# A change to a kernel

A Trainium2 kernel in raw Bass. Each change is traced through the code before it is run; then its result is given, and at the end why.

## The inputs

From the reference program:

~~~python
D_MODEL = 1024
BATCH = 1
SEQ = 2048
DEPTH = 1
DEC_BATCH = 8
DEC_SEQ = 8
PAST_LEN = 8192
PAGE_SIZE = 128
HEAD_DIM = 64
H_A = 8
Q_LORA = 384
KV_LORA = 256
QK_NOPE = 64
QK_ROPE = 32
V_HEAD = 64
H_B = 4
DILATED_PATTERNS = ((128, 1), (512, 4), (2048, 16))
WIN_MAX = 2048
ROT_DIM = HEAD_DIM // 4
H_C = 4
N_MEM = 256
MIX_A = H_A * V_HEAD
MIX_B = H_B * HEAD_DIM
MIX_C = H_C * HEAD_DIM
MIX_WIDTH = MIX_A + MIX_B + MIX_C
ROPE_THETA = 500000.0
EPS = 1e-6
Q_BLOCK = 128
ATT_SCALE = HEAD_DIM ** -0.5
MLA_SCALE = (QK_NOPE + QK_ROPE) ** -0.5
PROJ_SIZES = (Q_LORA, KV_LORA, QK_ROPE, MIX_B, MIX_B, MIX_B, MIX_C, MIX_WIDTH)
D_PROJ = sum(PROJ_SIZES)
SPLIT_POINTS = tuple(int(c) for c in np.cumsum(PROJ_SIZES)[:-1])
kernel_name = 'hymba_mla_dilated_memxattn_decode_step'
_drawn_inputs = setup_inputs
def setup_inputs(seed: int = 0) -> dict:
    key = jax.random.key(seed)
    ks = jax.random.split(key, 21)
    n_pages = PAST_LEN // PAGE_SIZE
    n_used = DEC_BATCH * n_pages
    n_pool = n_used + n_used // 4
    buf_len = min(WIN_MAX, PAST_LEN)
    def normal(k, shape, scale=1.0):
        return jax.random.normal(k, shape, jnp.float32) * scale
    def gain(k, n):
        return 1.0 + normal(k, (DEPTH, n), 0.01)
    page_table = jax.random.permutation(ks[5], n_pool)[:n_used].reshape(DEC_BATCH, n_pages).astype(jnp.int32)
    return {
        'x_prompt': normal(ks[0], (BATCH, SEQ, D_MODEL)),
        'x_sample': normal(ks[1], (DEC_BATCH, DEC_SEQ, D_MODEL)),
        'mem_prompt': normal(ks[2], (BATCH, N_MEM, D_MODEL)),
        'cache_ckv': normal(ks[3], (DEPTH, n_pool, PAGE_SIZE, KV_LORA)),
        'cache_krope': normal(ks[4], (DEPTH, n_pool, PAGE_SIZE, QK_ROPE)),
        'page_table': page_table,
        'cache_win_k': normal(ks[6], (DEPTH, DEC_BATCH, buf_len, H_B, HEAD_DIM)),
        'cache_win_v': normal(ks[7], (DEPTH, DEC_BATCH, buf_len, H_B, HEAD_DIM)),
        'cache_mem_k': normal(ks[8], (DEPTH, DEC_BATCH, N_MEM, H_C, HEAD_DIM)),
        'cache_mem_v': normal(ks[9], (DEPTH, DEC_BATCH, N_MEM, H_C, HEAD_DIM)),
        'norm_in': gain(ks[10], D_MODEL),
        'w_in': normal(ks[11], (DEPTH, D_MODEL, D_PROJ), D_MODEL ** -0.5),
        'q_a_norm': gain(ks[12], Q_LORA),
        'w_uq': normal(ks[13], (DEPTH, Q_LORA, H_A, QK_NOPE + QK_ROPE), Q_LORA ** -0.5),
        'kv_a_norm': gain(ks[14], KV_LORA),
        'w_uk': normal(ks[15], (DEPTH, KV_LORA, H_A, QK_NOPE), KV_LORA ** -0.5),
        'w_uv': normal(ks[16], (DEPTH, KV_LORA, H_A, V_HEAD), KV_LORA ** -0.5),
        'mem_norm': gain(ks[17], D_MODEL),
        'w_mem_kv': normal(ks[18], (DEPTH, D_MODEL, 2 * MIX_C), D_MODEL ** -0.5),
        'w_out': normal(ks[19], (DEPTH, MIX_WIDTH, D_MODEL), MIX_WIDTH ** -0.5),
        'norm_final': 1.0 + normal(ks[20], (D_MODEL,), 0.01),
    }
def setup_inputs(seed=0):
    import zlib
    import numpy as np
    out = dict(_drawn_inputs(seed))
    spreads = {}
    factors = {'cache_ckv': 7.248,
     'cache_krope': 8.0,
     'norm_in': 5.728,
     'q_a_norm': 8.0,
     'kv_a_norm': 5.792,
     'mem_norm': 5.769,
     'norm_final': 5.872}
    for name, (base, spread) in spreads.items():
        noise = np.random.default_rng([zlib.crc32(name.encode()), seed]).standard_normal(out[name].shape)
        drawn = base * np.exp(spread * noise) if base else spread * noise
        out[name] = jnp.asarray(drawn.astype(out[name].dtype))
    for name, factor in factors.items():
        out[name] = (out[name] * factor).astype(out[name].dtype)
    return out
~~~

## The kernel

This version passes the check below. Parts that the changes do not touch are left out, as marked.

~~~python
from contextlib import ExitStack
import numpy as np
import concourse.bass as bass
from concourse import mybir
F32 = mybir.dt.float32
F32R = mybir.dt.float32r
I32 = mybir.dt.int32
ALU = mybir.AluOpType
ACT = mybir.ActivationFunctionType
AXX = mybir.AxisListType.X
P = 128
D = 1024
DK = D // P
SEQ = 2048
NT_PROMPT = SEQ // P
DEC_B, DEC_T = 8, 8
NS = DEC_B * DEC_T
NT = NT_PROMPT + 1
TOK = NT * P
H_A, NOPE, ROPE, VH = 8, 64, 32, 64
QL, KVL = 384, 256
H_B, H_C, HD = 4, 4, 64
ROT = HD // 4
NMEM = 256
MIX_A = H_A * VH
# ... lines 26 to 32 left out
CHUNKS = [(0, QL + ROPE), (QL + ROPE, KVL + 256), (QL + ROPE + KVL + 256, 512), (QL + ROPE + KVL + 256 + 512, 256)]
W_COLS = sum(n for _, n in CHUNKS)
NC = len(CHUNKS)
FB_CQ, FB_CKV, FB_QC, FB_KR, FB_QB, FB_KB, FB_N = 0, 3, 5, 7, 8, 10, 12
# ... lines 37 to 40 left out
    def sb(self, name, shape, dt=F32):
        return self.stack.enter_context(self.nc.sbuf_tensor(f"{self.prefix}_{name}", shape, dt, side=self.side))
    def ps(self, name, shape):
        return self.stack.enter_context(self.nc.psum_tensor(f"{self.prefix}_{name}", shape, F32))
    def sem(self, name):
        self.sems.append(self.nc.alloc_semaphore(f"{self.prefix}_{name}"))
        return self.sems[-1]
# ... lines 48 to 51 left out
def mm3(pe, out, lhs, rhs, start, stop):
    (lh, ll), (rh, rl) = lhs, rhs
    pe.matmul(out, lh, rh, start=start, stop=False)
    pe.matmul(out, lh, rl, start=False, stop=False)
    return pe.matmul(out, ll, rh, start=False, stop=stop)
def input_projection(nc, io, in_rms, mkT, mv):
    RAW = 3
    with ExitStack() as stack:
        b = Buffers(nc, stack, "proj")
        w_hi = b.sb("w_hi", [P, DK, W_COLS], F32R)
        w_lo = b.sb("w_lo", [P, DK, W_COLS], F32R)
        w_raw = b.sb("w_raw", [P, RAW, W_COLS])
        gain = b.sb("gain", [P, DK])
        kv_gain = b.sb("kv_gain", [P, KVL])
        q_gain = b.sb("q_gain", [P, QL])
        ident = b.sb("ident", [P, P])
        x_raw = b.sb("x_raw", [P, 2, DK, P])
        x_hi = b.sb("x_hi", [P, 2, DK, P], F32R)
        x_lo = b.sb("x_lo", [P, 2, DK, P], F32R)
        rows = b.sb("rows", [P, 2, D])
        rot = b.sb("rot", [P, 2, 48])
# ... lines 73 to 92 left out
        acc = b.ps("acc", [P, NC, 512])
        tr = b.ps("tr", [P, 2, 4, P])
        mem_acc = b.ps("mem_acc", [P, MT, 512])
        mem_loaded, mem_gained, mem_squared, mem_mean, mem_root, mem_inverse, mem_projected, mem_kept, mem_turned, mem_stored = (
# ... lines 97 to 103 stand in the diff
        proj_done, stats_done, v_done, sq_done, r_done = (
            b.sem(n) for n in ("proj_done", "stats_done", "v_done", "sq_done", "r_done"))
        act_evac, dve_evac, staging_free, rope_done = (
            b.sem(n) for n in ("act_evac", "dve_evac", "staging_free", "rope_done"))
        tr_done, tr_evac, featT_free, stored, featT_stored, chain = (
            b.sem(n) for n in ("tr_done", "tr_evac", "featT_free", "stored", "featT_stored", "chain"))
        CHAIN = 9
# ... lines 111 to 120 stand in the diff
                sp.dma_start(x_raw[:, u, :, :], io["xT"].rearrange("(k p) t -> p k t", p=P)[:, :, bass.ds(n * P, P)]).then_inc(x_loaded[u], 16)
# ... lines 122 to 132 stand in the diff
                t = bass.ds(n * P, P)
# ... lines 134 to 158 left out
        def _(pool):
            def store(n, u):
                t = bass.ds(n * P, P)
                dst = io["featT"].rearrange("(f p) t -> p f t", p=P)
# ... lines 163 to 171 left out
            pool.sem_inc(featT_free, 3)
            with pool.Fori(0, NT_PROMPT // 2) as i:
# ... lines 174 to 176 left out
        @block.scalar
# ... lines 178 to 184 stand in the diff
                act.activation(x_hi[:, u, :, :], x_raw[:, u, :, :], ACT.Copy).then_inc(x_high, 1)
            def tile(n, k, u, last=False):
                act.wait_ge(rows_loaded[u], k * 16 + 16)
                act.activation(rows[:, u, :], rows[:, u, :], ACT.Square, accum_out=ss[:, u, 0:1]).then_inc(rows_used, 1)
                act.wait_ge(proj_done, n * NC + 2 * NC + 1)
                act.activation(junk[:, 0:QL], acc[:, 0, 0:QL], ACT.Square, accum_out=ss[:, u, 1:2])
                act.wait_ge(proj_done, n * NC + 2 * NC + 2)
                act.activation(junk[:, QL:], acc[:, 1, 0:KVL], ACT.Square, accum_out=ss[:, u, 2:3]).then_inc(stats_done, 1)
                act.wait_ge(v_done, n + 1)
                act.activation(sq[:, u, 0:1], v[:, u, 0:1], ACT.Sqrt)
                act.activation(sq[:, u, 1:2], v[:, u, 1:2], ACT.Sqrt)
                act.activation(sq[:, u, 2:3], v[:, u, 2:3], ACT.Sqrt).then_inc(sq_done, 1)
                if not last:
                    split(n + 1, k if u == 0 else k + 1, 1 - u)
                act.wait_ge(r_done, n + 1)
                act.wait_ge(staging_free, n + 1)
                act.wait_ge(dve_evac, n * 2 + 3)
                act.activation(kr_in[:, u, :], acc[:, 0, QL:QL + ROPE], ACT.Copy, scale=r[:, u, 0:1]).then_inc(act_evac, 1)
                act.wait_ge(dve_evac, n * 2 + 4)
                act.activation(qkb[:, u, 0:H_B, :], acc[:, 1, KVL:].rearrange("p (h d) -> p h d", d=HD), ACT.Copy, scale=r[:, u, 0:1]).then_inc(act_evac, 1)
                act.wait_ge(proj_done, n * NC + 2 * NC + 3)
                act.activation(qkb[:, u, H_B:, :], acc[:, 2, 0:256].rearrange("p (h d) -> p h d", d=HD), ACT.Copy, scale=r[:, u, 0:1])
# ... lines 207 to 216 stand in the diff
            tile(NT_PROMPT, NT_PROMPT // 2, 0, last=True)
# ... lines 218 to 229 left out
        def _(dve):
# ... lines 231 to 234 left out
            def split(n, u):
                dve.wait_ge(x_high, n + 1)
                dve.tensor_tensor(x_lo[:, u, :, :], x_raw[:, u, :, :], x_hi[:, u, :, :].bitcast(F32), ALU.subtract).then_inc(x_low, 1)
            def tile(n, u, last=False):
# ... lines 239 to 275 left out
                for g in range(3):
# ... lines 277 to 281 left out
                        dve.tensor_copy(featT[:, g, 0:3, :], tr[:, f, 0:3, :]).then_inc(tr_evac, 1)
# ... lines 283 to 293 stand in the diff
            dve.wait_ge(mem_loaded, 64)
            for k in range(DK):
                dve.tensor_scalar(mem_w[:, k, :], mem_w[:, k, :], mem_gain[:, k:k + 1], None, ALU.mult).then_inc(mem_gained, 1)
            tile(NT_PROMPT, 0, last=True)
# ... lines 298 to 305 left out
        def _(pe):
            pe.sem_inc(proj_done, 2 * NC)
            def project(n, u, c):
                if c == 0:
                    pe.wait_ge(x_low, n + 3)
                pe.wait_ge(act_evac, n * NC + c + 1)
                if c < 2:
                    pe.wait_ge(dve_evac, n * 2 + c + 1)
                c0, width = CHUNKS[c]
                for k in range(DK):
                    mm = mm3(pe, acc[:, c, 0:width], (x_hi[:, u, k, :], x_lo[:, u, k, :]),
                             (w_hi[:, k, c0:c0 + width], w_lo[:, k, c0:c0 + width]), k == 0, k == DK - 1)
                mm.then_inc(proj_done, 1)
# ... lines 319 to 331 left out
            def tile(n, u):
                project(n, u, 0)
                project(n, u, 1)
                transposes(n - 1, 1 - u)
                project(n, u, 2)
                project(n, u, 3)
# ... lines 338 to 350 stand in the diff
            pe.wait_ge(mem_gained, DK)
# ... lines 352 to 361 left out
class LatentWeights:
    CH = 512
    QK, KK = QL // P, KVL // P
    QPARTS = [(slice(0, 4), slice(0, NOPE)), (slice(4, 6), slice(NOPE, NOPE + ROPE))]
    def __init__(self, b):
        QK, KK = self.QK, self.KK
        self.wq_raw = b.sb("wq_raw", [P, H_A, QK, P])
        self.wk_raw = b.sb("wk_raw", [P, KK, H_A, NOPE])
# ... lines 370 to 373 left out
        self.ckv_raw = b.sb("ckv_raw", [P, KK, self.CH])
        self.ckv_hi, self.ckv_lo = (b.sb(n, [P, KK, self.CH], F32R) for n in ("ckv_hi", "ckv_lo"))
        self.wv_loaded, self.wk_loaded, self.wq_loaded, self.ckv_loaded = (
            b.sem(n) for n in ("wv_loaded", "wk_loaded", "wq_loaded", "ckv_loaded"))
        self.wv_high, self.wk_high, self.wq_high, self.ckv_high = (b.sem(n) for n in ("wv_high", "wk_high", "wq_high", "ckv_high"))
# ... lines 379 to 385 stand in the diff
        kT = b.sb("kT", [P, 2, SEQ])
        xT = b.sb("xT", [P, 2, SEQ])
        mask = b.sb("mask", [P, 2 * P])
        zeros = b.sb("zeros", [P, 2 * P])
        ident = b.sb("ident", [P, P])
# ... lines 391 to 400 left out
        part = b.sb("part", [P, NBUF, 3, H_B])
# ... lines 402 to 407 left out
        turned = b.ps("turned", [P, 2, H_B, 2, HD])
        outs = b.ps("outs", [P, 4, P])
        back = b.ps("back", [P, 512])
        consts, loaded, x_first, x_rest = b.sem("consts"), b.sem("loaded"), b.sem("x_first"), b.sem("x_rest")
        staged, scores_done, masked, biased, exp_done = (
            b.sem(n) for n in ("staged", "scores_done", "masked", "biased", "exp_done"))
        turned_done, turned_act, turned_dve, out_done, out_kept, back_done, result_done, dropped, part_done = (
            b.sem(n) for n in ("turned_done", "turned_act", "turned_dve", "out_done", "out_kept", "back_done", "result_done", "dropped", "part_done"))
# ... lines 416 to 429 left out
        def run(eng, slot, drain, drain_first=False, unrolled=()):
            def front(s, q):
                slot(q, 0, q, s, SEGS[s], [j for j in range(drain + 1) if j <= q], True)
            def behind(s, q):
                slot(NT_PROMPT + q, NT_PROMPT // NBUF, q, s, SEGS[s], [j for j in range(drain + 1) if j > q], False)
            for s, seg in enumerate(SEGS):
                for q in range(NBUF):
                    if not drain_first:
                        front(s, q)
                    if s and q < drain:
                        behind(s - 1, q)
                    if drain_first:
                        front(s, q)
                if seg in unrolled:
                    for w in range(NBUF, NT_PROMPT):
                        slot(w, w // NBUF, w % NBUF, s, seg, list(range(drain + 1)), False)
                    continue
                with eng.Fori(1, NT_PROMPT // NBUF) as i:
                    for q in range(NBUF):
                        slot(i * NBUF + q, i, q, s, seg, list(range(drain + 1)), False)
            for q in range(drain):
                behind(len(SEGS) - 1, q)
# ... lines 452 to 465 left out
        def _(sp):
            blocks = lambda f: io["featT"].rearrange("(f p) t -> p f t", p=P)[:, f:f + 2, 0:SEQ]
            sp.dma_start(xT[:, :, 0:NBUF * P], blocks(FB_QC)[:, :, 0:NBUF * P]).then_inc(x_first, 16)
            sp.dma_start(ident[:], io["ident"]).then_inc(consts, 16)
            sp.dma_start(xT[:, :, NBUF * P:], blocks(FB_QC)[:, :, NBUF * P:]).then_inc(x_rest, 16)
            sp.dma_start(mask[:], io["band_tri"]).then_inc(loaded, 16)
# ... lines 472 to 483 stand in the diff
                        sp.wait_ge(out_done, s * NT_PROMPT + w - NBUF + 1)
# ... lines 485 to 494 left out
                    if seg == "d1":
                        sp.wait_ge(stored[q], (s * NBUF + i) * 16)
                        if first and q == 0:
                            for u in range(NBUF):
                                sp.wait_ge(stored[u], (s - 1) * NBUF * 16)
                        if first and q == NBUF - 1:
                            for u in range(NBUF):
# ... lines 502 to 507 stand in the diff
                    iv = i if q >= 3 else i - 1
                    sp.wait_ge(result_done, s * NT_PROMPT + v + 1)
                    if seg in ("d16", "d4"):
                        dst = io["pat16" if seg == "d16" else "pat4"]
                        sp.dma_start(token_rows(dst, seg, v, iv, u), rec[:, u, 0, :]).then_inc(stored[u], 16)
                    else:
                        c0 = MIX_A if seg == "d1" else MIX_A + 256
                        sp.dma_start(io["mix"][bass.ds(v * P, P), c0:c0 + 256], out[:, u, :]).then_inc(stored[u], 16)
# ... lines 516 to 522 stand in the diff
            def add_patterns(v, qv, s):
# ... lines 524 to 531 left out
            wk_raw, wk_hi, wk_lo = (w[:].rearrange(by) for w, by in (
                (ahead.wk_raw, "p k h n -> p k (h n)"), (ahead.wk_hi, "p k g n -> p k (g n)"), (ahead.wk_lo, "p k g n -> p k (g n)")))
            wv_raw = ahead.wv_raw[:].rearrange("p k h n -> p k (h n)")
            def split_ahead(step):
# ... lines 536 to 553 left out
                elif step < 6 + 2 * ahead.QK:
                    k, low = divmod(step - 6, 2)
                    for gs, ns in ahead.QPARTS:
                        raw, by = ahead.wq_raw[:, :, k, ns], "p g (h n) -> p (g h) n"
                        high, rest = (part[:, k, gs, :].rearrange(by, n=ns.stop - ns.start) for part in (ahead.wq_hi, ahead.wq_lo))
                        if low:
                            pool.wait_ge(ahead.wq_high, len(ahead.QPARTS) * (k + 1))
                            pool.tensor_tensor(rest, raw, high.bitcast(F32), ALU.subtract).then_inc(ahead.wq_low, 1)
                        else:
                            pool.wait_ge(ahead.wq_loaded, 16 * H_A)
                            pool.tensor_copy(high, raw).then_inc(ahead.wq_high, 1)
            def slot(w, i, q, s, seg, stages, first):
                if 0 in stages:
                    stage(w, i, q, s, seg, first)
                if seg == "mem" and 0 in stages and w >= 2:
                    split_ahead(w - 2)
                if 2 in stages and seg == "d1":
                    add_patterns(w - 2, (q - 2) % NBUF, s)
            def stage(w, i, q, s, seg, first):
                u = q % 2
# ... lines 574 to 576 left out
                src = xT if seg == "mem" else qT
# ... lines 578 to 584 stand in the diff
            run(pool, slot, 2, unrolled=("mem",))
        @block.tensor
        def _(pe):
            pe.wait_ge(consts, 16)
            def slot(w, i, q, s, seg, stages, first):
# ... lines 590 to 597 left out
                        keys = mkT[rows, h // 2, :] if seg == "mem" else k_tile[rows, u, h // 2, (2 - n) * P:]
# ... lines 599 to 612 left out
                                val = mv[:, j, h * HD:(h + 1) * HD] if seg == "mem" else v_tile[:, qv, j, h * HD:(h + 1) * HD]
# ... lines 614 to 639 left out
        def _(act):
            def slot(w, i, q, s, seg, stages, first):
# ... lines 642 to 668 left out
        def _(dve):
# ... lines 670 to 673 left out
            def slot(w, i, q, s, seg, stages, first):
                base = s * NT_PROMPT
                if 0 in stages:
                    n, u = blocks_of(seg, q, first), q % 2
                    dve.wait_ge(scores_done, base + w + 1)
                    if not (s == 0 and first and q < 2):
                        dve.wait_ge(turned_done, base + w - 1)
# ... lines 681 to 687 stand in the diff
                        m = dve.tensor_tensor_reduce(probs[:, u, h, (2 - n) * P:], scores[:, u, h % 2, h // 2, (2 - n) * P:],
# ... lines 689 to 734 left out
        rows = H_A * DEC_T
# ... lines 736 to 739 left out
        self.acc = b.sb("acc", [P, DEC_B, KVL])
        self.rows_of = b.sb("rows_of", [P, DEC_B * (PAST // (8 * PAGE))], I32)
def prompt_latent_projections(nc, io, val, sample, ahead):
    CH = 512
# ... lines 744 to 748 left out
    BANKS = 7
# ... lines 750 to 752 left out
    Q = H_A * DEC_T
    by_head = lambda ap: ap.rearrange("p s (h t) -> p h s t", t=DEC_T)
    QK, KK = QL // P, KVL // P
    with ExitStack() as stack:
        b = Buffers(nc, stack, "lat")
        wq_raw, wq_hi, wq_lo, wk_hi, wk_lo, wv_hi, wv_lo = ahead.wq_raw, ahead.wq_hi, ahead.wq_lo, ahead.wk_hi, ahead.wk_lo, ahead.wv_hi, ahead.wv_lo
# ... lines 759 to 778 left out
        ident = b.sb("ident", [P, P])
# ... lines 780 to 785 left out
        acc = b.ps("acc", [P, BANKS, CH])
# ... lines 787 to 1061 left out
def prompt_latent_attention(nc, io, val):
    SB = 4
    CH = SB * P
# ... lines 1065 to 1086 left out
        m, scored, turned = 0, 0.0, 0.0
# ... lines 1088 to 1119 left out
        ident = b.sb("ident", [P, P])
# ... lines 1121 to 1125 left out
        turned = b.ps("turned", [P, 2, 2, CH])
        outs = b.ps("outs", [P, 2, CH])
        consts, k_loaded, q_loaded0, q_loaded1 = (b.sem(n) for n in ("consts", "k_loaded", "q_loaded0", "q_loaded1"))
# ... lines 1129 to 1231 left out
            def turn(u, p):
                i = UNITS[u][1]
                r = ring_at["turn", u, p]
                if r == 0:
                    pe.wait_ge(consts, 16)
                pe.wait_ge(exp_done, SB * u + SB)
                slot_free(r)
                for kb in range(2):
                    at = 2 * p + kb
                    for j in range(max(0, at - SB * i) if i or at > 1 else 0, SB):
                        for lane in range(2):
                            rows = slice(64 * lane, 64 * lane + 64)
                            mm = pe.transpose(turned[:, r % 2, lane, (kb * SB + j) * 64:(kb * SB + j + 1) * 64],
                                              probs[i][rows, j, at * P:(at + 1) * P], ident[rows, rows])
                mm.then_inc(ring_done, 1)
# ... lines 1247 to 1389 left out
class LateWeights:
    PAGES_AHEAD = 5
    def __init__(self, b):
        self.ckv = b.sb("ckv", [P, self.PAGES_AHEAD, 8, KVL])
        self.gain = b.sb("gain", [P, DK])
# ... lines 1395 to 1397 left out
        self.junk, self.y, self.rows = spare[:, D:], self.raw[:, 0, :], self.raw[:, 1:3, :]
        self.gate_loaded, self.x_loaded = b.sem("gate_loaded"), b.sem("x_loaded")
def sample_attention(nc, io, sample, late):
    GK = 8 * PAGE
    NG = PAST // GK
    NP = DEC_B * NG
    Q = H_A * DEC_T
    W = H_B * DEC_T
    AHEAD = late.PAGES_AHEAD
# ... lines 1407 to 1409 left out
    ITEMS = []
# ... lines 1411 to 1420 left out
    N = len(ITEMS)
# ... lines 1422 to 1426 left out
    past_item = [n for n in range(N) if ITEMS[n][0] == "past"]
# ... lines 1428 to 1432 left out
    with ExitStack() as stack:
        b = Buffers(nc, stack, "dec")
        rows_of = sample.rows_of
        ident = b.sb("ident", [P, P])
        ident2 = b.sb("ident2", [P, Q])
        w_v = b.sb("w_v", [P, H_A * 2, VH])
# ... lines 1439 to 1445 left out
        q_lat, q_rot, nb, total, acc = sample.q_lat, sample.q_rot, sample.nb, sample.total, sample.acc
        shrink = b.sb("shrink", [P, NP])
        part = b.sb("part", [P, NP])
        swap = b.sb("swap", [P, P])
# ... lines 1450 to 1471 left out
        turned = b.ps("turned", [P, 4, 512])
# ... lines 1473 to 1478 left out
        ident_loaded, consts = b.sem("ident_loaded"), b.sem("consts")
        ckv_loaded = [b.sem(f"ckv_loaded{i}") for i in range(AHEAD)]
        kr_loaded = [b.sem(f"kr_loaded{i}") for i in range(AHEAD)]
        k_turned, k_act, k_dve, kr_turned = (b.sem(n) for n in ("k_turned", "k_act", "k_dve", "kr_turned"))
# ... lines 1483 to 1496 left out
        @block.sync
# ... lines 1498 to 1507 stand in the diff
            sp.wait_ge(ways_set, 3)
            for dst, name in ((ways, "win_mult"), (ways_mask, "win_mask")):
                sp.dma_start(dst[0:W, 0:512], io[name][:, 0:512]).then_inc(ways_loaded, 16)
                sp.dma_start(dst[Q:Q + W, 0:512], io[name][:, 512:1024]).then_inc(ways_loaded, 16)
                sp.dma_start(dst[0:W, 512:], io[name][:, 1024:]).then_inc(ways_loaded, 16)
            def load_rows(dst, name, s, loaded):
                u = s % 2
                sparse = io[name][s, 0:SPARSE * 256, :].rearrange("(g k s) c -> s k g c", k=16, s=16)
                for t in range(DEC_T):
                    sp.dma_start(dst[16 * t:16 * t + 16, u, 0:SPARSE, :], sparse[t]).then_inc(loaded[u], 16)
                dense = io[name][s, SPARSE * 256:, :].rearrange("(g p) c -> p g c", p=P)
# ... lines 1519 to 1533 stand in the diff
            sp.dma_start(moved[:], acc_win[Q:Q + W, 0, :, :]).then_inc(win_moved, 16)
            sp.wait_ge(pv_done, past_item[NP - 5] + 1)
            sp.wait_ge(k_turned, 4 * past_item[NP - 5] + 4)
            sp.dma_start(late.x, io["xT"].rearrange("(k p) t -> p k t", p=P)[:, :, 0:P]).then_inc(late.x_loaded, 16)
# ... lines 1538 to 1544 left out
        def _(pool):
# ... lines 1546 to 1548 left out
            pool.indirect_dma_start(ckv[:, 0, :, :].rearrange("p m c -> p (m c)"), None, ckv_rows, rows).then_inc(ckv_loaded[0], 16)
# ... lines 1550 to 1555 stand in the diff
                pool.indirect_dma_start(kr[:, u, :], None, kr_rows, rows).then_inc(kr_loaded[u], 16)
                if n >= AHEAD:
                    pool.wait_ge(pv_done, past_item[n - AHEAD] + 1)
# ... lines 1559 to 1905 left out
def output_projection(nc, io, in_rms, late):
    with ExitStack() as stack:
        b = Buffers(nc, stack, "fin")
        wg_hi, wg_lo, wo_hi, wo_lo = (b.sb(n, [P, DK, D], F32R) for n in ("wg_hi", "wg_lo", "wo_hi", "wo_lo"))
        gain = late.gain
        f_gain = b.sb("f_gain", [P, D])
        ident = b.sb("ident", [P, P])
        x_raw, junk, out, rows = late.x, late.junk, late.y, late.rows
        x_hi = b.sb("x_hi", [P, DK, P], F32R)
# ... lines 1915 to 1922 stand in the diff
        y = b.ps("y", [P, 2, 512])
        consts, w_high, w_low = b.sem("consts"), b.sem("w_high"), b.sem("w_low")
        out_loaded = [b.sem(f"out_loaded{k}") for k in range(DK)]
        rows_loaded = [b.sem(f"rows_loaded{i}") for i in range(2)]
        x_loaded, mix_loaded, x_high, x_low = (b.sem(n) for n in ("x_loaded", "mix_loaded", "x_high", "x_low"))
        gate_done, silu_done, gated_done, turned_done, high_done, low_done, y_done = (
# ... lines 1929 to 1934 left out
        def _(sp):
# ... lines 1936 to 1940 left out
            def load(n, u):
                t = bass.ds(n * P, P)
                sp.wait_ge(gated_done, n + 1)
                sp.dma_start(mix[:], io["mix"][t, :]).then_inc(mix_loaded, 16)
                sp.wait_ge(normed, n + 1)
                sp.dma_start(rows[:, u, :], io["x"][t, :]).then_inc(rows_loaded[u], 16)
# ... lines 1947 to 1969 left out
        def run(eng, slot, then=None):
            slot(0, 0, 0, back=False)
            if then:
                then()
            with eng.Fori(0, (NT - 3) // 2) as i:
# ... lines 1975 to 1986 stand in the diff
            act.wait_ge(late.x_loaded, 16)
            act.activation(x_hi[:], late.x, ACT.Copy).then_inc(x_high, 1)
            act.wait_ge(late.gate_loaded, 16 * 5)
            for j in range(DK):
                act.activation(wg_hi[:, j, :], late.raw[:, j, :], ACT.Copy, scale=gain[:, j:j + 1]).then_inc(w_high, 1)
            def split_out():
# ... lines 1993 to 2011 stand in the diff
                    act.wait_ge(meansq, n)
                    act.activation(sq[:, 1 - u:2 - u], v[:, 1 - u:2 - u], ACT.Sqrt).then_inc(root, 1)
            run(act, slot, split_out)
        @block.vector
        def _(dve):
            dve.sem_inc(x_low, 1)
            dve.sem_inc(gated_done, 1)
            dve.sem_inc(low_done, 2)
            dve.sem_inc(summed, 2)
            dve.sem_inc(normed, 2)
            def split_out():
# ... lines 2023 to 2029 stand in the diff
            dve.wait_ge(x_high, 1)
            dve.tensor_tensor(x_lo[:], late.x, x_hi[:].bitcast(F32), ALU.subtract)
            dve.tensor_copy(rms[:, 0:1], in_rms[:, 0:1]).then_inc(x_low, 1)
            for j in range(DK):
                dve.wait_ge(w_high, j + 1)
# ... lines 2035 to 2056 stand in the diff
                    dve.tensor_scalar(v[:, w:w + 1], ss[:, w:w + 1], 1.0 / D, EPS, ALU.mult, ALU.add).then_inc(meansq, 1)
                    dve.wait_ge(root, n)
                    dve.reciprocal(r[:, w:w + 1], sq[:, w:w + 1]).then_inc(inverted, 1)
                    dve.wait_ge(inverted, n)
                    dve.wait_ge(out_free, n)
                    dve.scalar_tensor_tensor(out, rows[:, w, :], r[:, w:w + 1], f_gain[:], ALU.mult, ALU.mult).then_inc(normed, 1)
            run(dve, slot, split_out)
        @block.tensor
# ... lines 2065 to 2071 stand in the diff
                pe.wait_ge(silu_done, n * 2 + c + 1)
                cols = slice(c * 512, (c + 1) * 512)
                for k in range(DK):
                    mm = mm3(pe, gate[:, c, :], (x_hi[:, k, :], x_lo[:, k, :]), (wg_hi[:, k, cols], wg_lo[:, k, cols]), k == 0, k == DK - 1)
                mm.then_inc(gate_done, 1)
            def turn(n):
                pe.wait_ge(gated_done, n + 2)
                for c in range(2):
                    pe.wait_ge(low_done, n * 2 + c + 1)
# ... lines 2081 to 2094 stand in the diff
            pe.wait_ge(silu_done, 2)
            for k in range(DK):
                pe.wait_ge(w_low, k + 1)
                for c in range(2):
                    cols = slice(c * 512, (c + 1) * 512)
                    mm = mm3(pe, gate[:, c, :], (x_hi[:, k, :], x_lo[:, k, :]), (wg_hi[:, k, cols], wg_lo[:, k, cols]), k == 0, k == DK - 1)
# ... lines 2101 to 2113 stand in the diff
    with ExitStack() as stack:
        b = Buffers(nc, stack, "keep")
        in_rms = b.sb("in_rms", [P, NT])
# ... lines 2117 to 2139 left out
    rows = [16 * (16 * g + p % 16) + p // 16 for g in range(6) for p in range(P)] + list(range(1536, WIN + DEC_T))
# ... lines 2141 to 2195 left out
    arrays, io = {}, {}
# ... lines 2197 to 2199 left out
        io[name] = nc.dram_tensor(f"in_{name}", a.shape, mybir.dt.from_np(a.dtype), kind="ExternalInput").ap()
    for name, shape in OUTS.items():
        io[name] = nc.dram_tensor(name, shape, F32, kind="ExternalOutput").ap()
    for name, shape in SCRATCH.items():
        io[name] = nc.dram_tensor(name, shape, F32).ap()
# ... lines 2205 to 2214 left out
~~~

## The check

Each version is built for the chip and then run in the instruction-level simulator with its race detector on. The run must end, and the outputs must be finite and agree with the reference within bounds. A version can fail by a data race, a semaphore race, a deadlock, NaN or inf, wrong values, a read of memory that it has not written, or a refusal by the build. The simulator fills memory that was never written with NaN and refuses most reads of bytes that still belong to an earlier tile. The race detector takes semaphore waits and drains, with what follows from them, as order. Queue order serves between TensorE's matmuls and transposes, except in the row-tile case below; on another engine it does not order a compute instruction's write after an earlier compute instruction's read, whatever the distance. It also counts as data races, when nothing orders them, two engines on one PSUM bank and 32-partition quadrant, reads included; two matmuls from different row tiles of one tiling mode into one bank and quadrant; and two Pool instructions in which different Q7 cores both read or both write the same 16 partitions, the cores being counted from each operand's start partition. A wait on an engine's compute instruction covers its earlier compute instructions. Most reads of SBUF or PSUM bytes last written under another tensor's name are refused, padding included.

## Change 1, to the kernel above

~~~diff
--- before.py
+++ after.py
@@ -97,7 +97,7 @@
             b.sem(n) for n in ("mem_loaded", "mem_gained", "mem_squared", "mem_mean", "mem_root", "mem_inverse", "mem_projected", "mem_kept",
                                "mem_turned", "mem_stored"))
         w_loaded = [b.sem(f"w_loaded{i}") for i in range(RAW)]
-        w_high, w_low, consts = b.sem("w_high"), b.sem("w_low"), b.sem("consts")
+        w_high, w_low, gained, x_first, consts = (b.sem(n) for n in ("w_high", "w_low", "gained", "x_first", "consts"))
         x_loaded = [b.sem(f"x_loaded{i}") for i in range(2)]
         rows_loaded = [b.sem(f"rows_loaded{i}") for i in range(2)]
         rows_used, x_high, x_low = b.sem("rows_used"), b.sem("x_high"), b.sem("x_low")
@@ -111,10 +111,11 @@
         block = stack.enter_context(nc.Block())
         @block.sync
         def _(sp):
-            sp.dma_start(gain[:], io["in_gain"]).then_inc(consts, 16)
-            sp.dma_start(ident[:], io["ident"]).then_inc(consts, 16)
-            sp.dma_start(kv_gain[:], io["kv_gain"].rearrange("(o n) -> o n", o=1).broadcast_to([P, KVL])).then_inc(consts, 16)
-            sp.dma_start(q_gain[:], io["q_gain"].rearrange("(o n) -> o n", o=1).broadcast_to([P, QL])).then_inc(consts, 16)
+            sp.dma_start(gain[:], io["in_gain"]).then_inc(gained, 16)
+            def load_weights(k):
+                if k >= RAW:
+                    sp.wait_ge(w_low, k - RAW + 1)
+                sp.dma_start(w_raw[:, k % RAW, :], io["w_in"][k * P:(k + 1) * P, :]).then_inc(w_loaded[k % RAW], 16)
             def load(n, k, u):
                 sp.wait_ge(x_low, n + 1)
                 sp.wait_ge(rope_done, n + 1)
@@ -122,11 +123,21 @@
                 sp.dma_start(rot[:, u, :], io["rot"][bass.ds(n * P, P), :]).then_inc(x_loaded[u], 16)
                 sp.wait_ge(rows_used, n + 1)
                 sp.dma_start(rows[:, u, :], io["x"][bass.ds(n * P, P), :]).then_inc(rows_loaded[u], 16)
-            load(0, 0, 0)
-            for k in range(DK):
-                if k >= RAW:
-                    sp.wait_ge(w_low, k - RAW + 1)
-                sp.dma_start(w_raw[:, k % RAW, :], io["w_in"][k * P:(k + 1) * P, :]).then_inc(w_loaded[k % RAW], 16)
+            load_weights(0)
+            sp.wait_ge(x_low, 1)
+            sp.dma_start(x_raw[:, 0, :, :], io["xT"].rearrange("(k p) t -> p k t", p=P)[:, :, 0:P]).then_inc(x_first, 16)
+            sp.sem_inc(x_loaded[0], 16)
+            for k in range(1, RAW):
+                load_weights(k)
+            sp.wait_ge(rope_done, 1)
+            sp.dma_start(rot[:, 0, :], io["rot"][0:P, :]).then_inc(x_loaded[0], 16)
+            sp.wait_ge(rows_used, 1)
+            sp.dma_start(rows[:, 0, :], io["x"][0:P, :]).then_inc(rows_loaded[0], 16)
+            sp.dma_start(ident[:], io["ident"]).then_inc(consts, 16)
+            sp.dma_start(kv_gain[:], io["kv_gain"].rearrange("(o n) -> o n", o=1).broadcast_to([P, KVL])).then_inc(consts, 16)
+            sp.dma_start(q_gain[:], io["q_gain"].rearrange("(o n) -> o n", o=1).broadcast_to([P, QL])).then_inc(consts, 16)
+            for k in range(RAW, DK):
+                load_weights(k)
             def store(n, u):
                 sp.wait_ge(rope_done, n + 3)
                 sp.wait_ge(act_evac, NC * n + 2 * NC)
@@ -178,7 +189,6 @@
         def _(act):
             act.sem_inc(rows_used, 2)
             act.sem_inc(act_evac, NC)
-            act.wait_ge(consts, 64)
             def split(n, k, u):
                 act.wait_ge(x_loaded[u], k * 32 + 32)
                 act.wait_ge(proj_done, n * NC + NC)
@@ -207,10 +217,15 @@
                 act.activation(vb[:, u, :], acc[:, 2, 256:512], ACT.Copy, scale=r[:, u, 0:1]).then_inc(act_evac, 1)
                 act.wait_ge(proj_done, n * NC + 2 * NC + 4)
                 act.activation(qc[:, u, :], acc[:, 3, 0:256], ACT.Copy, scale=r[:, u, 0:1]).then_inc(act_evac, 1)
-            split(0, 0, 0)
+            act.wait_ge(gained, 16)
             for k in range(DK):
                 act.wait_ge(w_loaded[k % RAW], 16 * (k // RAW + 1))
                 act.activation(w_hi[:, k, :], w_raw[:, k % RAW, :], ACT.Copy, scale=gain[:, k:k + 1]).then_inc(w_high, 1)
+                if k == 0:
+                    act.wait_ge(x_first, 16)
+                    act.activation(x_hi[:, 0, :, :], x_raw[:, 0, :, :], ACT.Copy).then_inc(x_high, 1)
+            act.wait_ge(consts, 48)
+            act.wait_ge(x_loaded[0], 32)
             with act.Fori(0, NT_PROMPT // 2) as i:
                 for u in range(2):
                     tile(i * 2 + u, i, u)
@@ -283,11 +298,12 @@
                     else:
                         dve.tensor_copy(featT[:, g, :, :], tr[:, f, :, :]).then_inc(tr_evac, 1)
                 assert links[0] == CHAIN
-            split(0, 0)
             for k in range(DK):
                 dve.wait_ge(w_high, k + 1)
                 dve.scalar_tensor_tensor(w_lo[:, k, :], w_raw[:, k % RAW, :], gain[:, k:k + 1], w_hi[:, k, :].bitcast(F32),
                                          ALU.mult, ALU.subtract).then_inc(w_low, 1)
+                if k == 0:
+                    split(0, 0)
             with dve.Fori(0, NT_PROMPT // 2) as i:
                 for u in range(2):
                     tile(i * 2 + u, u)
@@ -338,13 +354,21 @@
             pe.wait_ge(x_low, 3)
             pe.wait_ge(act_evac, NC)
             pe.wait_ge(dve_evac, 2)
-            for k in range(DK):
+            def first(c, k):
+                c0, width = CHUNKS[c]
+                return mm3(pe, acc[:, c, 0:width], (x_hi[:, 0, k, :], x_lo[:, 0, k, :]),
+                           (w_hi[:, k, c0:c0 + width], w_lo[:, k, c0:c0 + width]), k == 0, k == DK - 1)
+            by_chunk = 3
+            for k in range(DK - by_chunk):
                 pe.wait_ge(w_low, k + 1)
-                for c, (c0, width) in enumerate(CHUNKS):
-                    mm = mm3(pe, acc[:, c, 0:width], (x_hi[:, 0, k, :], x_lo[:, 0, k, :]),
-                             (w_hi[:, k, c0:c0 + width], w_lo[:, k, c0:c0 + width]), k == 0, k == DK - 1)
-                    if k == DK - 1:
-                        mm.then_inc(proj_done, 1)
+                for c in range(NC):
+                    first(c, k)
+            for c in range(NC):
+                for k in range(DK - by_chunk, DK):
+                    if c == 0:
+                        pe.wait_ge(w_low, k + 1)
+                    mm = first(c, k)
+                mm.then_inc(proj_done, 1)
             with pe.Fori(0, NT_PROMPT // 2) as i:
                 tile(i * 2 + 1, 1)
                 tile(i * 2 + 2, 0)
@@ -379,7 +403,7 @@
         self.wv_low, self.wk_low, self.wq_low, self.ckv_low = (b.sem(n) for n in ("wv_low", "wk_low", "wq_low", "ckv_low"))
 def prompt_windows_and_memory(nc, io, mkT, mv, ahead):
     REC = 256 + 2 * H_B
-    NBUF = 4
+    NBUF, PART = 4, SEQ // 4
     with ExitStack() as stack:
         b = Buffers(nc, stack, "win")
         qT = b.sb("qT", [P, 2, SEQ])
@@ -472,12 +496,17 @@
             for k in range(ahead.KK):
                 sp.dma_start(ahead.wv_raw[:, k, :, :], io["w_uv"][:, k * P:(k + 1) * P, :].rearrange("h p n -> p h n")).then_inc(ahead.wv_loaded, 16)
             sp.dma_start(ahead.ckv_raw[:], io["featT"].rearrange("(f p) t -> p f t", p=P)[:, FB_CKV:FB_CKV + ahead.KK, 0:ahead.CH]).then_inc(ahead.ckv_loaded, 16)
-            for k in range(ahead.KK):
-                sp.dma_start(ahead.wk_raw[:, k, :, :], io["w_uk"][:, k * P:(k + 1) * P, :].rearrange("h p n -> p h n")).then_inc(ahead.wk_loaded, 16)
-            for h in range(H_A):
-                sp.dma_start(ahead.wq_raw[:, h, :, :], io["w_uq"][h].rearrange("(k p) n -> p k n", p=P)).then_inc(ahead.wq_loaded, 16)
-            sp.dma_start(qT[:], blocks(FB_QB)).then_inc(loaded, 16)
-            sp.dma_start(kT[:], blocks(FB_KB)).then_inc(loaded, 16)
+            def load_ahead(w):
+                if w == 4:
+                    for k in range(ahead.KK):
+                        sp.dma_start(ahead.wk_raw[:, k, :, :], io["w_uk"][:, k * P:(k + 1) * P, :].rearrange("h p n -> p h n")).then_inc(ahead.wk_loaded, 16)
+                elif 5 <= w < 5 + SEQ // PART:
+                    for dst, f in ((qT, FB_QB), (kT, FB_KB)):
+                        part = slice((w - 5) * PART, (w - 4) * PART)
+                        sp.dma_start(dst[:, :, part], blocks(f)[:, :, part]).then_inc(loaded, 16)
+                elif 9 <= w < 9 + H_A // 2:
+                    for h in (2 * (w - 9), 2 * (w - 9) + 1):
+                        sp.dma_start(ahead.wq_raw[:, h, :, :], io["w_uq"][h].rearrange("(k p) n -> p k n", p=P)).then_inc(ahead.wq_loaded, 16)
             def slot(w, i, q, s, seg, stages, first):
                 if 0 in stages and seg != "mem":
                     if not (s == 1 and first):
@@ -502,6 +531,8 @@
                                 sp.wait_ge(stored[u], s * NBUF * 16)
                         sp.dma_start(rec[:, q, 1, :], token_rows(io["pat16"], seg, w, i, q)).then_inc(rec_loaded[q], 16)
                         sp.dma_start(rec[:, q, 2, :], token_rows(io["pat4"], seg, w, i, q)).then_inc(rec_loaded[q], 16)
+                if seg == "mem" and 0 in stages:
+                    load_ahead(w)
                 if 3 in stages:
                     v = w - 3
                     u, qq = (q - 3) % NBUF, q
@@ -516,7 +547,7 @@
                 if stages == [3] and s == len(SEGS) - 1:
                     for u in range(NBUF):
                         sp.wait_ge(stored[u], (s + 1) * NBUF * 16)
-            run(sp, slot, 3)
+            run(sp, slot, 3, unrolled=("mem",))
         @block.gpsimd
         def _(pool):
             pool.memset(zeros[:], 0.0).then_inc(zeroed, 1)
@@ -578,7 +609,7 @@
                 if seg == "mem":
                     pool.wait_ge(x_first if first else x_rest, 16)
                 elif first:
-                    pool.wait_ge(loaded, 48)
+                    pool.wait_ge(loaded, 16 + 32 * SEQ // PART)
                 pool.tensor_copy(q_tile[:, u, :, :], strided(src, seg, w, i, q, 0, P)).then_inc(staged, 2 if seg == "mem" else 1)
                 if seg != "mem":
                     pool.tensor_copy(k_tile[:, u, :, (2 - n) * P:], strided(kT, seg, w, i, q, n - 1, n * P)).then_inc(staged, 1)
@@ -681,7 +712,7 @@
                     if not (s == 0 and first):
                         dve.wait_ge(stored[q], (s * NBUF + i) * 16)
                     if seg == "d16" and first:
-                        dve.wait_ge(loaded, 48)
+                        dve.wait_ge(loaded, 16 + 32 * SEQ // PART)
                     dve.sem_inc(ready_to_mask, 1)
                     add = zeros if seg == "mem" else mask
                     for h in range(H_B):
@@ -1498,10 +1529,6 @@
         def _(sp):
             feat = io["featT"].rearrange("(f p) t -> p f t", p=P)
             sp.dma_start(ident[:], io["ident"]).then_inc(ident_loaded, 16)
-            sp.dma_start(w_v[:], io["w_uv"].rearrange("h (k p) n -> p (h k) n", p=P)).then_inc(consts, 16)
-            for h in range(2):
-                sp.dma_start(ident2[h * Q:(h + 1) * Q, :], io["ident"][h * Q:(h + 1) * Q, h * Q:(h + 1) * Q]).then_inc(consts, 16)
-                sp.dma_start(swap[h * Q:(h + 1) * Q, :], io["ident"][(1 - h) * Q:(2 - h) * Q, :]).then_inc(consts, 16)
             for dst, f in ((qbT, FB_QB), (kbT, FB_KB), (qcT, FB_QC)):
                 sp.dma_start(dst[:], feat[:, f:f + 2, new]).then_inc(win_consts, 16)
             sp.dma_start(own_head[:], io["own_head"]).then_inc(win_consts, 16)
@@ -1519,15 +1546,23 @@
                 sp.dma_start(dst[:, u, SPARSE:, :], dense).then_inc(loaded[u], 16)
             for s in range(DEC_B):
                 u = s % 2
-                if s >= 2:
+                if s < 2:
+                    sp.wait_ge(k_turned, 4 * (past_item[4 * s] + 1))
+                else:
                     sp.wait_ge(scores_done, item_of["rest", s - 2, 1] + 1)
                 load_rows(k_rows, "win_k", s, win_k_loaded)
                 sp.dma_start(mem_kT[:, u, :, :], io["mem_kT"][s].rearrange("(h p) m -> p h m", p=P)).then_inc(win_k_loaded[u], 16)
-                if s >= 2:
+                if s < 2:
+                    sp.wait_ge(k_turned, 4 * (past_item[4 * s + 1] + 1))
+                else:
                     sp.wait_ge(pv_done, item_of["rest", s - 2, 1] + 1)
                 load_rows(v_rows, "win_v", s, win_v_loaded)
                 sp.dma_start(v_new[:, u, :], io["wv_out"][SEQ + s * DEC_T:SEQ + (s + 1) * DEC_T, :]).then_inc(win_v_loaded[u], 16)
                 sp.dma_start(mem_v[:, u, :, :], io["mem_v"][s].rearrange("(g p) c -> p g c", p=P)).then_inc(win_v_loaded[u], 16)
+            sp.dma_start(w_v[:], io["w_uv"].rearrange("h (k p) n -> p (h k) n", p=P)).then_inc(consts, 16)
+            for h in range(2):
+                sp.dma_start(ident2[h * Q:(h + 1) * Q, :], io["ident"][h * Q:(h + 1) * Q, h * Q:(h + 1) * Q]).then_inc(consts, 16)
+                sp.dma_start(swap[h * Q:(h + 1) * Q, :], io["ident"][(1 - h) * Q:(2 - h) * Q, :]).then_inc(consts, 16)
             sp.dma_start(late.gain[:], io["in_gain"]).then_inc(late.gate_loaded, 16)
             sp.wait_ge(acc_done, item_of["rest", LAST, 1] + 1)
             sp.wait_ge(exp_done, item_of["rest", LAST, 1] + 1)
@@ -1550,6 +1585,8 @@
             pool.indirect_dma_start(kr[:, 0, :], None, kr_rows, rows).then_inc(kr_loaded[0], 16)
             for n in range(1, NP):
                 u = n % AHEAD
+                if 2 <= n < AHEAD:
+                    pool.wait_ge(k_turned, 4 * (past_item[n - 2] + 1))
                 if n >= AHEAD:
                     pool.wait_ge(kr_turned, n - AHEAD + 1)
                 rows = bass.IndirectOffsetOnAxis(ap=rows_of[:, n:n + 1], axis=0)
@@ -1915,8 +1952,8 @@
         x_lo = b.sb("x_lo", [P, DK, P], F32R)
         mix = b.sb("mix", [P, D])
         gated = b.sb("gated", [P, D])
-        m_hi = b.sb("m_hi", [P, 2, 4, P], F32R)
-        m_lo = b.sb("m_lo", [P, 2, 4, P], F32R)
+        m_hi = b.sb("m_hi", [P, 2, 2, 4, P], F32R)
+        m_lo = b.sb("m_lo", [P, 2, 2, 4, P], F32R)
         rms, ss, v, sq, r = (b.sb(n, [P, 2]) for n in ("rms", "ss", "v", "sq", "r"))
         gate = b.ps("gate", [P, 2, 512])
         turned = b.ps("turned", [P, 2, 4, P])
@@ -1975,12 +2012,12 @@
                 slot(i * 2 + 1, i, 1)
                 slot(i * 2 + 2, i + 1, 0)
             slot(NT - 2, (NT - 2) // 2, 1)
-            slot(NT - 1, (NT - 1) // 2, 0, ahead=False)
-            slot(NT, NT // 2, 1, front=False, ahead=False)
+            slot(NT - 1, (NT - 1) // 2, 0, ahead=False, last=True)
+            slot(NT, NT // 2, 1, front=False, ahead=False, split=False)
         @block.scalar
         def _(act):
             act.sem_inc(silu_done, 2)
-            def split(n):
+            def split_x(n):
                 act.wait_ge(x_loaded, n * 16)
                 act.wait_ge(gate_done, n * 2 + 1)
                 act.activation(x_hi[:], x_raw, ACT.Copy).then_inc(x_high, 1)
@@ -1993,19 +2030,23 @@
                 for j in range(DK):
                     act.wait_ge(out_loaded[j], 16)
                     act.activation(wo_hi[:, j, :], late.raw[:, j, :], ACT.Copy).then_inc(w_high, 1)
-            def slot(n, k, u, front=True, ahead=True, back=True):
-                if back:
-                    for c in range(2):
-                        act.wait_ge(turned_done, n * 2 + c)
-                        act.wait_ge(y_done, n * 2 - 1)
-                        act.activation(m_hi[:, c, :, :], turned[:, c, :, :], ACT.Copy).then_inc(high_done, 1)
+            def split_mixed(n, u):
+                for c in range(2):
+                    act.wait_ge(turned_done, n * 2 + c)
+                    act.wait_ge(y_done, n * 2 - 1)
+                    act.activation(m_hi[:, 1 - u, c, :, :], turned[:, c, :, :], ACT.Copy).then_inc(high_done, 1)
+            def slot(n, k, u, front=True, ahead=True, back=True, split=True, last=False):
+                if back and split:
+                    split_mixed(n, u)
                 if front:
                     for c in range(2):
                         act.wait_ge(gate_done, n * 2 + c + 2)
                         act.wait_ge(turned_done, n * 2 + 1)
                         act.activation(gated[:, c * 512:(c + 1) * 512], gate[:, c, :], ACT.Silu, scale=rms[:, u:u + 1]).then_inc(silu_done, 1)
                 if ahead:
-                    split(n + 1)
+                    split_x(n + 1)
+                if last:
+                    split_mixed(n + 1, 1 - u)
                 if back:
                     act.wait_ge(summed, n * 2 + 2)
                     act.activation(junk, rows[:, 1 - u, :], ACT.Square, accum_out=ss[:, 1 - u:2 - u]).then_inc(squared, 1)
@@ -2023,7 +2064,7 @@
                 for j in range(DK):
                     dve.wait_ge(w_high, DK + j + 1)
                     dve.tensor_tensor(wo_lo[:, j, :], late.raw[:, j, :], wo_hi[:, j, :].bitcast(F32), ALU.subtract).then_inc(w_low, 1)
-            def split(n, u):
+            def split_x(n, u):
                 dve.wait_ge(x_high, n + 1)
                 dve.tensor_tensor(x_lo[:], x_raw, x_hi[:].bitcast(F32), ALU.subtract)
                 dve.tensor_copy(rms[:, u:u + 1], in_rms[:, bass.ds(n, 1)]).then_inc(x_low, 1)
@@ -2035,22 +2076,26 @@
                 dve.scalar_tensor_tensor(wg_lo[:, j, :], late.raw[:, j, :], gain[:, j:j + 1], wg_hi[:, j, :].bitcast(F32),
                                          ALU.mult, ALU.subtract).then_inc(w_low, 1)
             dve.wait_ge(consts, 32)
-            def slot(n, k, u, front=True, ahead=True, back=True):
-                if back:
-                    for c in range(2):
-                        dve.wait_ge(high_done, n * 2 - 1 + c)
-                        dve.tensor_tensor(m_lo[:, c, :, :], turned[:, c, :, :], m_hi[:, c, :, :].bitcast(F32), ALU.subtract).then_inc(low_done, 1)
+            def split_mixed(n, u):
+                for c in range(2):
+                    dve.wait_ge(high_done, n * 2 - 1 + c)
+                    dve.tensor_tensor(m_lo[:, 1 - u, c, :, :], turned[:, c, :, :], m_hi[:, 1 - u, c, :, :].bitcast(F32), ALU.subtract).then_inc(low_done, 1)
+            def slot(n, k, u, front=True, ahead=True, back=True, split=True, last=False):
+                if back and split:
+                    split_mixed(n, u)
                 if front:
                     dve.wait_ge(silu_done, n * 2 + 4)
                     dve.wait_ge(mix_loaded, n * 16 + 16)
                     dve.tensor_tensor(gated[:], gated[:], mix[:], ALU.mult).then_inc(gated_done, 1)
                 if ahead:
-                    split(n + 1, 1 - u)
+                    split_x(n + 1, 1 - u)
+                if last:
+                    split_mixed(n + 1, 1 - u)
                 if back:
                     w = 1 - u
                     dve.wait_ge(rows_loaded[w], k * 16 + 16 * u)
                     for c in range(2):
-                        dve.wait_ge(y_done, n * 2 + c)
+                        dve.wait_ge(y_done, n * 2 + c + 2)
                         part = rows[:, w, c * 512:(c + 1) * 512]
                         dve.tensor_tensor(part, part, y[:, c, :], ALU.add).then_inc(summed, 1)
                     dve.wait_ge(squared, n)
@@ -2065,7 +2110,7 @@
         def _(pe):
             pe.sem_inc(gate_done, 1)
             pe.sem_inc(turned_done, 1)
-            pe.sem_inc(y_done, 1)
+            pe.sem_inc(y_done, 3)
             def gates(n, c):
                 if c == 0:
                     pe.wait_ge(x_low, n + 2)
@@ -2081,14 +2126,16 @@
                     for j in range(4):
                         mm = pe.transpose(turned[:, c, j, :], gated[:, (4 * c + j) * P:(4 * c + j + 1) * P], ident[:])
                     mm.then_inc(turned_done, 1)
-            def project(n):
+            def project(n, u, between=None):
                 pe.wait_ge(low_done, n * 2 + 4)
                 pe.wait_ge(w_low, W)
                 for c in range(2):
+                    if c and between:
+                        between()
                     pe.wait_ge(summed, n * 2 + c + 1)
                     cols = slice(c * 512, (c + 1) * 512)
                     for k in range(DK):
-                        mm = mm3(pe, y[:, c, :], (m_hi[:, k // 4, k % 4, :], m_lo[:, k // 4, k % 4, :]),
+                        mm = mm3(pe, y[:, c, :], (m_hi[:, u, k // 4, k % 4, :], m_lo[:, u, k // 4, k % 4, :]),
                                  (wo_hi[:, k, cols], wo_lo[:, k, cols]), k == 0, k == DK - 1)
                     mm.then_inc(y_done, 1)
             pe.wait_ge(x_low, 2)
@@ -2101,13 +2148,17 @@
                     if k == DK - 1:
                         mm.then_inc(gate_done, 1)
             pe.wait_ge(consts, 32)
-            with pe.Fori(1, NT) as n:
+            def tile(n, u, between=None):
                 gates(n, 0)
                 turn(n - 1)
                 gates(n, 1)
-                project(n - 1)
-            turn(NT - 1)
-            project(NT - 1)
+                project(n - 1, u, between)
+            with pe.Fori(0, (NT - 3) // 2) as i:
+                tile(i * 2 + 1, 0)
+                tile(i * 2 + 2, 1)
+            tile(NT - 2, 0)
+            tile(NT - 1, 1, between=lambda: turn(NT - 1))
+            project(NT - 1, 0)
 SCRATCH = {"featT": (FB_N * P, TOK), "mix": (TOK, D), "pat16": (SEQ, 264), "pat4": (SEQ, 264),
            "mla_qn": (H_A * NOPE, SEQ), "mla_qr": (H_A * ROPE, SEQ), "mla_k": (H_A * NOPE, SEQ)}
 def program(nc, io):
~~~

### Trace

1. Hunks in the diff's order.
- Projection semaphores: adds `gained`, `x_first`.
- Projection sync queue: `gain` goes to `gained`. `x_raw[:, 0]` goes to `x_first`, with `sp.sem_inc(x_loaded[0], 16)`. `rot`, `rows`, `ident`, `kv_gain`, `q_gain` come later, and `load_weights` runs in three parts.
- Projection ScalarE: `consts` 64 becomes `gained` 16, later `consts` 48 and `x_loaded[0]` 32. The first x split moves behind weight 0.
- Projection VectorE: `split(0, 0)` moves behind weight 0.
- Projection TensorE: the last three k of the first tile go chunk by chunk (`acc`, `proj_done`).
- Windows sync queue: `PART` = 512. The `wk`, `qT`, `kT` and `wq` loads move into `load_ahead(w)`, mem is unrolled, and `loaded` is awaited at `16 + 32 * SEQ // PART`.
- Sample attention: `w_v`, `ident2`, `swap` load last. New `k_turned` waits appear on sync and Pool.
- Output projection: `m_hi`/`m_lo` gain a two-slot axis, `y_done` is preset to 3, and the last turn moves between the two chunks of `project`.

2. Projection counts. Does `x_loaded[0]` still mean what later waits assume? Tile 0 gives 16 from `sp.sem_inc` and 16 from the `rot` DMA, making 32. Tile 2 adds two DMAs, making 64, and `split` with k = 1 waits `k * 32 + 32` = 64. The next DMA on `x_loaded[0]` is load(2), behind `sp.wait_ge(rope_done, n + 1)` = 3. `store` uses `rope_done, n + 3` for tile n, so 3 means tile 0's rope, which needs ScalarE's evacuations after its wait of 32. `x_hi[:, 0]` is written after `x_first` 16, which covers `x_raw[:, 0]`. VectorE reads `gain` only after `w_high`, which follows ScalarE's `gained` wait. `consts` receives three DMAs, and 48 is what ScalarE waits.

3. Can the projection queues block each other? The sync queue issues weights 0, 1, 2, x, `rot` and `rows` before its first real wait, `w_low >= 1` in `load_weights(3)`. `w_low` 1 needs `w_high` 1, hence `gained` and `w_loaded[0]`, all already issued. VectorE's `split(0, 0)` then needs `x_high` 1, hence `x_first`, also issued. TensorE does not gate these loads. Nothing printed closes a cycle.

4. TensorE's first tile. k = 0..4 run across chunks, then each chunk takes k = 5, 6, 7. `w_low` 6, 7, 8 are awaited during c = 0, covering the other chunks. Each `acc[:, c, :]` is one 2 KiB bank, and start is set only at k = 0, so accumulation survives. `proj_done` rises once per chunk, in order 0..3. ScalarE reading bank 0 while TensorE writes bank 1 touches different banks.

5. Windows, `loaded`. The mask gives 16, and four parts of `qT` and `kT` give 4 * 2 * 16 = 128, for 144. The waits evaluate to 16 + 65536 // 512 = 144. `load_ahead` runs at w = 5..8 for parts 0:512 through 1536:2048. The count and ranges agree.

6. Windows, `wq_loaded`. Sync issues heads 0,1 at w = 9; 2,3 at w = 10; 4,5 at w = 11; 6,7 at w = 12. Pool consumes in `split_ahead(w - 2)`. At w = 8 the step is 6, `divmod(0, 2)` gives k = 0, low = 0, and the branch runs `pool.wait_ge(ahead.wq_loaded, 16 * H_A)`, which is 128. All eight DMAs are needed, so Pool at w = 8 waits for what sync issues at w = 12. Is sync free to run four slots ahead?

7. Sync's progress. In a full mem slot, `load_ahead(w)` comes first, then stage 3 with `v = w - 3` and `sp.wait_ge(result_done, s * NT_PROMPT + v + 1)`. Before slot 12 it must finish slot 11, where v = 8: with mem as segment 0, `result_done >= 9`, meaning mem tiles 0..8 are finished. `wq_loaded` stands at 96 then (heads 0..5).

8. Pool's progress. `slot` calls `stage(w, ...)` before `split_ahead`. Pool has staged tiles 0..8 when it blocks, and tile 9 is staged only in slot 9, behind the blocked wait. The question is whether tile 8 can finish with tile 9 never staged.

9. VectorE's progress. Its `slot` begins with `if 0 in stages` and `dve.wait_ge(scores_done, base + w + 1)`. At w = 9 this needs tile 9's scores, computed from the `q_tile` that Pool has not written. VectorE therefore stops at the head of slot 9. Its work on tile 8 up to there is stage 0, the scores and masking (`tensor_tensor_reduce` into `probs`). Later stages serve earlier tiles, as sync's `w - 3` and Pool's `w - 2` show, so the VectorE share of turning tile 8 (`turned_dve`) falls in slot 9 or later.

The instructions that increment `result_done` and `turned_dve` are left out. The printed `turned_done, base + w - 1` wait, which asks at slot w only for tile w - 2, agrees with the later stages trailing. Tile 8's result cannot appear without them.

10. The cycle. Pool slot 8 waits `wq_loaded` 128; the last two DMAs are in sync slot 12; sync slot 11 waits tile 8's result; that needs VectorE beyond slot 9's head; that needs tile 9 scored; that needs Pool slot 9. Could another queue supply `wq_loaded`? The printed loads of `wq_raw` moved as a block out of the unconditional list into `load_ahead`, so no. No slot timing changes this, because the counts are fixed.

11. Sample attention. Pool's new wait for n = 2..4 asks `k_turned` of item n - 2, whose pages Pool has already requested. Sync waits `past_item[0]`, `[1]`, `[4]`, `[5]` for s = 0 and 1. `w_v`, `ident2` and `swap` now follow all row loads. Whether `consts` is awaited early lies in lines left out, so no finding there.

12. Output projection. `m_hi` slot 1 - u is rewritten for tile n - 1 after `y_done >= 2n - 1`. With preset 3, that is 2n - 4 real increments, tile n - 3 complete, the previous user of that slot. VectorE reads `y` chunk c of tile n - 1 after 2n + c + 2, real 2n + c - 1, which is that chunk. The slots agree: `project(0, 0)` reads slot 0, written at slot n = 1 with u = 1. `last=True` at n = 16, u = 0 writes tile 16 through `split_mixed(17, 1)` into slot 0, read by `project(NT - 1, 0)`. The moved turn waits `low_done` 33 + c; if its VectorE preset is 2, that is tile 15's chunk c. Growth is 8 KiB per partition, and the total cannot be formed.

13. Weighing. The projection and output hunks close by their counts. The certain fault is in the window phase: Pool's wait for all eight `wq` DMAs at w = 8 against sync's last issue at w = 12, behind `result_done` 9. It is met on every schedule, before later phases start. The forecast is a hang.

Verdict before the run: it deadlocks (chance of passing: 5 in 100).

### Result

The version deadlocked.

~~~text
DeadlockException: Deadlock detected!
simulate(): machine quiescent with 7 timeline(s) still parked — deadlock:
  Core 0: PE waits for PL, PL waits for SP, SP waits for DVE, DVE waits for PE.
  The program has branches, so an instruction said to be still to come may never run.
  Core 0: PE is stuck at I-2247 (EventSemaphore, just before kernel.py:630): win_staged (Sem116) is 18 and must be >= 20. PL I-1729 (TensorCopy, kernel.py:613) would add 2, but comes 3 instructions after I-1724, where PL is stuck; 54 more instructions would add to it.
  Core 0: PL is stuck at I-1724 (TensorCopy, kernel.py:595): ahead_wq_loaded (Sem102) is 64 and must be >= 128. SP I-1295 (DMACopy, kernel.py:509) would add 16, but comes 1 instruction after I-1294, where SP is stuck; 3 more instructions would add to it.
  Core 0: SP is stuck at I-1294 (DMACopy, kernel.py:546): win_result_done (Sem127) is 7 and must be >= 8. DVE I-4015 (TensorTensor, kernel.py:760) adds 1 on each pass of its loop, and DVE is stuck in that loop at I-4020; 29 more instructions would add to it.
  Core 0: DVE is stuck at I-4020 (EventSemaphore, just before kernel.py:719): win_scores_done (Sem117) is 9 and must be >= 10. PE I-2202 (Matmult, kernel.py:630) adds 1 on each pass of its loop, and PE is stuck in that loop at I-2247; 27 more instructions would add to it.
  Core 0: ACT is stuck at I-3520 (EventSemaphore, just before kernel.py:679): win_out_done (Sem124) is 7 and must be >= 8. PE I-2215 (Matmult, kernel.py:645) adds 1 on each pass of its loop, and PE is stuck in that loop at I-2247; 29 more instructions would add to it.
~~~

## Trying a fix

Steps 6 and 10 found this fault: `ahead_wq_loaded` is 64 of 128, and the sync queue is parked on `win_result_done`, 7 of 8, at slot 10, one slot earlier than step 7 put it. The `wq_raw` loads have to precede slot 10's wait; exchanging their slots with the `qT`/`kT` parts does that.

~~~diff
--- before.py
+++ after.py
@@ -501,10 +501,10 @@
                     for k in range(ahead.KK):
                         sp.dma_start(ahead.wk_raw[:, k, :, :], io["w_uk"][:, k * P:(k + 1) * P, :].rearrange("h p n -> p h n")).then_inc(ahead.wk_loaded, 16)
-                elif 5 <= w < 5 + SEQ // PART:
+                elif 9 <= w < 9 + SEQ // PART:
                     for dst, f in ((qT, FB_QB), (kT, FB_KB)):
-                        part = slice((w - 5) * PART, (w - 4) * PART)
+                        part = slice((w - 9) * PART, (w - 8) * PART)
                         sp.dma_start(dst[:, :, part], blocks(f)[:, :, part]).then_inc(loaded, 16)
-                elif 9 <= w < 9 + H_A // 2:
-                    for h in (2 * (w - 9), 2 * (w - 9) + 1):
+                elif 5 <= w < 5 + H_A // 2:
+                    for h in (2 * (w - 5), 2 * (w - 5) + 1):
                         sp.dma_start(ahead.wq_raw[:, h, :, :], io["w_uq"][h].rearrange("(k p) n -> p k n", p=P)).then_inc(ahead.wq_loaded, 16)
             def slot(w, i, q, s, seg, stages, first):
~~~

All eight `wq_raw` loads are now issued by slot 8, behind a wait for only 5 results, while Pool blocked at slot 8 allows 7. The `qT`/`kT` parts end at slot 12, behind 9 results; Pool and VectorE await 144 only in `d16`, after all 16 mem tiles are staged. Counts and space stay the same. The remaining risk is a second fault hidden behind this one, likeliest around the late `consts` loads of sample attention. Chance of passing: 82 in 100.

The patched version passed the check.

The run confirms that the exchange closes the cycle and that no second fault lay behind it; the patched version was not run on a chip. It cures the fault and adds no wait. It gives up the early `qT`/`kT` parts, now issued at slots 9 to 12. By the counts, starting Pool's step 6 two slots later, at w = 10, would also do; that was not run. "Pool and VectorE await 144 only in `d16`" is false of Pool: its `elif first:` holds in each segment but mem.

## Why change 1 failed

The rule is from the code: a wait must not need an increment that lies behind its own later progress. The earlier passing kernel has the same Pool wait but issued every `wq_raw` load up front, before any slot of the sync queue. A chip would hang too: the counts and queue order are fixed by the code (not run).

The trace in hindsight. The forecast was right, by the right kind of cycle. Step 6 decided it.

Step 7 is false in where sync stops: "`wq_loaded` stands at 96 then (heads 0..5)". Sync parks one slot earlier, waiting for tile 7's result, with `wq_loaded` at 64. Step 10's "sync slot 11 waits tile 8's result" and step 13's "behind `result_done` 9" are true of the code, but sync never reaches that wait. Step 8's question about tile 8 was therefore not the first stop; tile 7 already cannot finish.

Step 9 rested on left-out lines for `result_done` and `turned_dve`; the message confirms that `result_done` stays at 7 while VectorE is stuck in slot 9. Step 11's doubt on `consts` is closed by the patched version, which passed and leaves that part alone.

To carry over. When up-front loads are spread over later pipeline slots of one queue, compare the slot that issues the last increment with the slot where the consumer waits for the full count, and check that the issuing queue's own waits in between do not need that consumer's later slots.
